# A change to a kernel

A Trainium2 kernel in Tile for eight cores. Each change is traced through the code before it is run; then its result is given, and at the end why.

## The inputs

From the reference program:

~~~python
D_MODEL = 1024
BATCH = 1
SEQ = 256
DEPTH = 2
HEAD_DIM = 64
MIX_WIDTH = D_MODEL
MOBA_HEADS = 6
MLSTM_HEADS = 4
SWA_Q_HEADS = 6
SWA_KV_HEADS = 2
MOBA_WIDTH = MOBA_HEADS * HEAD_DIM
MLSTM_WIDTH = MLSTM_HEADS * HEAD_DIM
SWA_Q_WIDTH = SWA_Q_HEADS * HEAD_DIM
SWA_KV_WIDTH = SWA_KV_HEADS * HEAD_DIM
MOBA_BLOCK = 256
MOBA_TOPK = 3
MOBA_Q_CHUNK = 64
MLSTM_CHUNK = 64
CONV_WIDTH = 4
SWA_WINDOW = 128
ROPE_THETA = 10000.0
D_FF = 4 * D_MODEL
NORM_EPS = 1e-6
IN_SPLITS = (MOBA_WIDTH, MOBA_WIDTH, MOBA_WIDTH, SWA_Q_WIDTH, SWA_KV_WIDTH, SWA_KV_WIDTH, 2 * MLSTM_WIDTH, MLSTM_WIDTH, MLSTM_WIDTH, MLSTM_HEADS, MLSTM_HEADS)
IN_WIDTH = sum(IN_SPLITS)
kernel_name = 'hybrid_moba_mlstm_swa_block'
_drawn_inputs = setup_float32
def setup_float32(seed: int = 0) -> dict:
    key = jax.random.key(0)
    ks = jax.random.split(key, 17)
    f32 = jnp.float32
    def nrm(k, shape, scale):
        return jax.random.normal(k, shape, f32) * scale
    return {
        'x': nrm(ks[0], (BATCH, SEQ, D_MODEL), 1.0),
        'ln1': 1.0 + nrm(ks[1], (DEPTH, D_MODEL), 0.02),
        'w_in': nrm(ks[2], (DEPTH, D_MODEL, IN_WIDTH), D_MODEL ** -0.5),
        'conv_w': nrm(ks[3], (DEPTH, CONV_WIDTH, 2 * MLSTM_WIDTH), CONV_WIDTH ** -0.5),
        'conv_b': nrm(ks[4], (DEPTH, 2 * MLSTM_WIDTH), 0.02),
        'igate_b': nrm(ks[5], (DEPTH, MLSTM_HEADS), 0.1),
        'fgate_b': jnp.linspace(3.0, 6.0, MLSTM_HEADS, dtype=f32)[None] + nrm(ks[6], (DEPTH, MLSTM_HEADS), 0.1),
        'mlstm_norm': 1.0 + nrm(ks[7], (DEPTH, MLSTM_HEADS, HEAD_DIM), 0.02),
        'moba_q_norm': 1.0 + nrm(ks[8], (DEPTH, HEAD_DIM), 0.02),
        'moba_k_norm': 1.0 + nrm(ks[9], (DEPTH, HEAD_DIM), 0.02),
        'swa_q_norm': 1.0 + nrm(ks[10], (DEPTH, HEAD_DIM), 0.02),
        'swa_k_norm': 1.0 + nrm(ks[11], (DEPTH, HEAD_DIM), 0.02),
        'swa_sinks': nrm(ks[12], (DEPTH, SWA_Q_HEADS), 1.0),
        'w_out': nrm(ks[13], (DEPTH, MIX_WIDTH, D_MODEL), MIX_WIDTH ** -0.5),
        'ln2': 1.0 + nrm(ks[14], (DEPTH, D_MODEL), 0.02),
        'w_up': nrm(ks[15], (DEPTH, D_MODEL, D_FF), D_MODEL ** -0.5),
        'w_down': nrm(ks[16], (DEPTH, D_FF, D_MODEL), D_FF ** -0.5),
    }
def setup_float32(seed=0):
    import zlib
    import numpy as np
    out = dict(_drawn_inputs(seed))
    spreads = {}
    factors = {'conv_b': 4.236,
     'igate_b': 64.0,
     'mlstm_norm': 4.718,
     'moba_q_norm': 8.0,
     'moba_k_norm': 8.0,
     'swa_q_norm': 8.0,
     'swa_k_norm': 8.0,
     'swa_sinks': 57.353}
    for name, (base, spread) in spreads.items():
        noise = np.random.default_rng([zlib.crc32(name.encode()), seed]).standard_normal(out[name].shape)
        drawn = base * np.exp(spread * noise) if base else spread * noise
        out[name] = __import__('jax').numpy.asarray(drawn.astype(out[name].dtype))
    for name, factor in factors.items():
        out[name] = (out[name] * factor).astype(out[name].dtype)
    return out
def setup_inputs():
    return {k: jnp.asarray(v).astype(jnp.bfloat16) for k, v in setup_float32(0).items()}
~~~

## The kernel

This version passes the check below. Parts that the changes do not touch are left out, as marked.

~~~python
import numpy as np
import ml_dtypes
from concourse import mybir
import concourse.bass as bass
BF = mybir.dt.bfloat16
F16 = mybir.dt.float16
F32 = mybir.dt.float32
ACT = mybir.ActivationFunctionType
ALU = mybir.AluOpType
AX = mybir.AxisListType
G = [list(range(8))]
NEG = -1.0e30
EPS = 1e-6
def input_shard_spec():
    cores = ("core_a", "core_b", "hbm")
    return {
        "w_out": (None, None, cores),
        "w_up": (None, None, cores),
        "w_down": (None, cores, None),
    }
def _consts():
    p = np.arange(128)[:, None]
# ... lines 23 to 34 left out
    rows = []
# ... lines 36 to 44 left out
def kernel(tc, ins, outs):
    nc = tc.nc
    out = outs[0]
    V, S, P, T, SY = nc.vector, nc.scalar, nc.gpsimd, nc.tensor, nc.sync
    pid = nc.partition_id()
    only = "this arm runs only on the cores whose index gives a value in this range"
# ... lines 51 to 54 left out
    ORD = tc.manual_schedule(engines={mybir.EngineType.SP, mybir.EngineType.PE})
    ORD.__enter__()
    def after(inst, target):
        tc.add_manual_dep(inst.ins, target.ins.name, mybir.DependencyInfo(mybir.DependencyClass.Sync, mybir.DependencyReason.DATA), reason="keep the DMA engines free for the exchange")
    with tc.sbuf_pool(name="cst", bufs=1) as cp, tc.sbuf_pool(name="act", bufs=1) as ap, tc.psum_pool(name="ps", bufs=7) as pp, tc.psum_pool(name="wps", bufs=1) as wp_:
        def ps(dt=F32):
            return pp.tile([128, 512 if dt == F32 else 1024], dt, tag="ps", name="ps")
        xn = cp.tile([128, 2, 1024], BF, name="xn")
        lnr = cp.tile([32, 128], BF, name="lnr")
        S.dma_start(out=lnr[0:16, :], in_=ins["ln1"].rearrange("l (k p) -> (l k) p", p=128))
        S.dma_start(out=lnr[16:32, :], in_=ins["ln2"].rearrange("l (k p) -> (l k) p", p=128))
# ... lines 66 to 68 left out
        w_in = [cp.tile([128, 8, 520], BF, name=f"w_in{l}") for l in range(2)]
        w_out = [cp.tile([128, 8, 128], BF, name=f"w_out{l}") for l in range(2)]
        w_up = [cp.tile([128, 8, 512], BF, name=f"w_up{l}") for l in range(2)]
        w_dn = [cp.tile([128, 4, 1024], BF, name=f"w_dn{l}") for l in range(2)]
        gnr = cp.tile([2, 2, 64], BF, name="gnr")
        snkb = cp.tile([128, 2, 2], BF, name="snkb")
        igb = cp.tile([128, 2, 2, 4], BF, name="igb")
        mln = cp.tile([128, 2, 4, 64], BF, name="mln")
        cwr = cp.tile([8, 2, 128], BF, name="cwr")
        cbr = cp.tile([2, 2, 128], BF, name="cbr")
        cst = cp.tile([128, 896], BF, name="cst")
        cossin = cst[:, 0:512].bitcast(F16)
        amask = cst[:, 512:896]
        def load_cst(l):
            if l == 0:
                SY.dma_start(out=cst[:], in_=d_cst[bass.ds(pid * 128, 128), :])
# ... lines 85 to 87 left out
            def ld(k0, k1, c0, c1, off):
                view = src[:, k0:k1, off:off + c1 - c0] if isinstance(off, int) else src[:, k0:k1, bass.ds(off, c1 - c0)]
                i = SY.dma_start(out=w[:, k0:k1, c0:c1], in_=view)
                if first is not None:
                    after(i, first)
# ... lines 93 to 132 left out
        def load_w_out(l, first=None):
            src = ins["w_out"][l]
            ds = [
                SY.dma_start(out=w_out[l][:, 0:3, :], in_=src[0:384, :].rearrange("(k p) n -> p k n", p=128)),
                SY.dma_start(out=w_out[l][:, 6:8, :], in_=src[384:640, :].rearrange("(k p) n -> p k n", p=128)),
                SY.dma_start(out=w_out[l][0:64, 3:6, :], in_=src[640:832, :].rearrange("(k p) n -> p k n", p=64)),
                SY.dma_start(out=w_out[l][64:128, 3:6, :], in_=src[832:1024, :].rearrange("(k p) n -> p k n", p=64)),
            ]
            if first is not None:
                for d in ds:
                    after(d, first)
        def load_ffn(l, first=None):
            for k in range(0, 8, 2):
                d = SY.dma_start(out=w_up[l][:, k:k + 2, :], in_=ins["w_up"][l, 128 * k:128 * (k + 2), :].rearrange("(k p) n -> p k n", p=128))
                if first is not None:
                    after(d, first)
            for k in range(4):
                d = SY.dma_start(out=w_dn[l][:, k, :], in_=ins["w_down"][l, 128 * k:128 * (k + 1), :])
                if first is not None:
                    after(d, first)
        load_w_out(0)
        load_ffn(0)
        ident32 = cp.tile([128, 128], F32, name="ident32")
        P.memset(ident32[:], 0.0)
        P.affine_select(out=ident32[:], in_=ident32[:], compare_op=ALU.not_equal, fill=1.0, base=0, pattern=[[-1, 128]], channel_multiplier=1)
        ident = cp.tile([128, 128], BF, name="ident")
        V.tensor_copy(ident[:], ident32[:])
        ident16 = cp.tile([128, 128], F16, name="ident16")
        V.tensor_copy(ident16[:], ident32[:])
        ones_bf = cp.tile([128, 128], BF, name="ones_bf")
        V.memset(ones_bf[:], 1.0)
        ones32 = cp.tile([128, 128], F32, name="ones32")
        V.memset(ones32[:], 1.0)
        triu32 = cp.tile([128, 128], F32, name="triu32")
        P.affine_select(out=triu32[:], in_=ones32[:], compare_op=ALU.is_ge, fill=0.0, base=0, pattern=[[1, 128]], channel_multiplier=-1)
        zero32 = cp.tile([128, 256], F32, name="zero32")
        P.memset(zero32[:], 0.0)
        xc = cp.tile([128, 2, 259], BF, name="xc")
        P.memset(xc[:, :, 0:3], 0.0)
        v1 = cp.tile([128, 2, 2, 65], BF, name="v1")
        P.memset(v1[:, :, :, 64:65], 1.0)
        epsc = cp.tile([128, 1], F32, name="epsc")
        V.memset(epsc[:], EPS)
        wz = cp.tile([128, 512], BF, name="wz")
        P.memset(wz[:], 0.0)
        wps = wp_.tile([128, 512], F32, tag="warm", name="warm")
        def warm(n):
            for _ in range(n):
                T.matmul(wps[:], lhsT=wz[:, 0:128], rhs=wz[:], start=True, stop=True)
        warm(9)
        pt = ps(BF)
        T.transpose(pt[:, 0:32], lnr[:, :], ident[0:32, 0:32])
        prm = cp.tile([128, 4, 8], F32, name="prm")
        V.tensor_copy(prm[:], pt[:, 0:32].rearrange("p (a k) -> p a k", a=4))
        gown = cp.tile([128, 4], F32, name="gown")
        V.tensor_copy(gown[:], prm[:, :, bass.ds(pid, 1)].rearrange("p a k -> p (a k)"))
        xsq = ap.tile([128, 1024], BF, name="xsq")
        ms = ap.tile([128, 2], F32, name="ms0")
        xh = cp.tile([128, 2, 1024], F16, name="xh")
        xsq1 = ap.tile([128, 1024], BF, name="xsq1")
        S.activation(xsq[:], xn[:, 0, :], ACT.Square, accum_out=ms[:, 0:1])
        V.scalar_tensor_tensor(xsq1[:], xn[:, 1, :], 1.0, xn[:, 1, :], op0=ALU.mult, op1=ALU.mult, accum_out=ms[:, 1:2])
        S.activation(ms[:], ms[:], ACT.Ln, scale=1.0 / 1024, bias=epsc[:])
        S.activation(ms[:], ms[:], ACT.Exp, scale=-0.5)
        for m in range(2):
            V.tensor_scalar(xh[:, m, :], xn[:, m, :], ms[:, m:m + 1], None, op0=ALU.mult)
        xT = cp.tile([128, 8, 256], F16, name="xT0")
        for k2 in range(0, 8, 2):
            pt = ps(F16)
            for k in range(2):
                for m in range(2):
                    T.transpose(pt[:, 256 * k + 128 * m:256 * k + 128 * m + 128], xh[:, m, 128 * (k2 + k):128 * (k2 + k + 1)], ident16[:])
            V.tensor_scalar(xT[:, k2, :], pt[:, 0:256], prm[:, 0, k2:k2 + 1], None, op0=ALU.mult)
            S.activation(xT[:, k2 + 1, :], pt[:, 256:512], ACT.Copy, scale=prm[:, 0, k2 + 1:k2 + 2])
        xo_ = ap.tile([128, 2, 128], BF, name="xo_")
        V.tensor_copy(xo_[:], xn[:, :, bass.ds(pid * 128, 128)])
        def exchange(src, sq_src, name, pre=0, post=8):
            dst = ap.tile([128, 8, 256], BF, name=name)
            rows = ap.tile([8, 256], F32, name=name + "st")
            mine = None
            if sq_src is not None:
                warm(pre)
                sq = ap.tile([128, 256], BF, name="sqo")
                S.activation(sq[:], sq_src, ACT.Square)
                st = ps()
                T.matmul(st[0:1, 0:256], lhsT=ones_bf[:, 0:1], rhs=sq[:], start=True, stop=True)
                mine = ap.tile([1, 256], F32, name="strow")
                S.copy(mine[:], st[0:1, 0:256])
            warm(post)
            with tc.collective(replica_groups=G, shared_outs=[dst[:]] + ([rows[:]] if mine is not None else []), sems=2) as cc:
                r0, r1 = cc.sems
                inc = cc.remote_dma_broadcast_einops(dst[:], src[:], remote_sem=r0, repeat="R p f -> S p R f")
                if mine is not None:
                    inc1 = cc.remote_dma_broadcast_einops(rows[:], mine[:], remote_sem=r1, repeat="R p f -> S (R p) f")
                cc.wait_inc(r0, inc, acquire=[dst[:]])
                if mine is not None:
                    cc.wait_inc(r1, inc1, acquire=[rows[:]])
            return dst, rows
        def alltoall(src, name):
            dst = ap.tile([128, 8, 256], BF, name=name)
            with tc.collective(replica_groups=G, shared_outs=[dst[:]], sems=1) as cc:
                (recv,) = cc.sems
                inc = cc.remote_dma_broadcast_einops(dst[:], src[:], remote_sem=recv, rearrange="R p S f -> S p R f")
                cc.wait_inc(recv, inc, acquire=[dst[:]])
            return dst
        def natural_ms(rows, name):
            t = ps()
            for m in range(2):
                T.matmul(t[:, m:m + 1], lhsT=rows[:, 128 * m:128 * m + 128], rhs=ones32[0:8, 0:1], start=True, stop=True)
            r = ap.tile([128, 2], F32, name=name)
            V.tensor_scalar(r[:], t[:, 0:2], 1.0 / 1024, EPS, op0=ALU.mult, op1=ALU.add)
            return r
        def power(dst, src, e, **kw):
            S.activation(dst, src, ACT.Ln, **kw)
            S.activation(dst, dst, ACT.Exp, scale=e)
        tab = cp.tile([128, 2, 2, 2, 256], F16, name="tab")
        am = cp.tile([128, 2, 2, 386], BF, name="am")
        gT_ = cp.tile([128, 2, 2, 2], F32, name="gT_")
        perm = cp.tile([128, 128], F16, name="perm")
        bones = cp.tile([128, 128], BF, name="bones")
        def attention_setup():
            swap = lambda t, i: t.rearrange("p (g s e) -> p g s e", s=2, e=32)[:, :, i, :]
            for i in range(2):
                V.tensor_copy(swap(perm[:], i), swap(ident16[:], 1 - i))
# ... lines 257 to 259 left out
            gd = ap.tile([2, 2, 2, 128], BF, name="gd")
            for q in range(2):
                V.tensor_copy(gd[:, q, 0, :].rearrange("p (h d) -> p h d", h=2), gnr[:, q, :].unsqueeze(1).to_broadcast([2, 2, 64]))
                for i in range(2):
                    V.tensor_copy(swap(gd[:, q, 1, :], i), swap(gd[:, q, 0, :], 1 - i))
            pt = ps(BF)
            for q in range(2):
                for i in range(2):
                    T.transpose(pt[:, 4 * q + 2 * i:4 * q + 2 * i + 2], gd[:, q, i, :], ident[0:2, 0:2])
            V.tensor_scalar(gT_[:, 0], pt[:, 0:4].rearrange("p (i l) -> p i l", i=2), 0.125, None, op0=ALU.mult)
            V.tensor_copy(gT_[:, 1], pt[:, 4:8].rearrange("p (i l) -> p i l", i=2))
            tables(0)
            V.tensor_copy(am[:, :, :, 0:128].rearrange("p l h s -> p (l h) s"), amask[:, 0:128].unsqueeze(1).to_broadcast([128, 4, 128]))
            V.tensor_copy(am[:, :, :, 129:385].rearrange("p l h s -> p (l h) s"), amask[:, 128:384].unsqueeze(1).to_broadcast([128, 4, 256]))
            for c in (128, 385):
                V.tensor_copy(am[:, :, :, c], snkb[:])
        def tables(l):
            for q in (1, 0):
                for i in range(2):
                    V.tensor_scalar(tab[:, l, q, i, :], cossin[:, 256 * i:256 * i + 256], gT_[:, q, i, l:l + 1], None, op0=ALU.mult)
        def replicated_rstd(rows, name):
            rep = ps()
            T.matmul(rep[:, 0:256], lhsT=ones32[0:8, :], rhs=rows[:], start=True, stop=True)
            rr = ap.tile([128, 256], F32, name=name)
            power(rr[:], rep[:, 0:256], -0.5, scale=1.0 / 1024, bias=epsc[:])
            return rr
        def natural_rstd(rows, name):
            t = ps()
            for m in range(2):
                T.matmul(t[:, m:m + 1], lhsT=rows[:, 128 * m:128 * m + 128], rhs=ones32[0:8, 0:1], start=True, stop=True)
            rs = ap.tile([128, 2], F32, name=name)
            power(rs[:], t[:, 0:2], -0.5, scale=1.0 / 1024, bias=epsc[:])
            return rs
        def attention(l, xT, rows, yT):
            W = w_in[l]
            if rows is not None:
                rr = replicated_rstd(rows, "rra")
                rs = natural_rstd(rows, "rsa")
            pq = [None, None]
            for q in (1, 0):
                t = ps()
                for k in range(8):
                    T.matmul(t[:, 0:256], lhsT=W[:, k, 128 * q:128 * q + 128], rhs=xT[:, k, :], start=(k == 0), stop=(k == 7))
                pq[q] = t
            pv = ps()
            def values(m):
                for k in range(8):
                    T.matmul(pv[:, 128 * m:128 * m + 128], lhsT=xT[:, k, 128 * m:128 * (m + 1)], rhs=W[:, k, 256:384], start=(k == 0), stop=(k == 7))
            if l == 0:
                values(0)
                values(1)
                attention_setup()
            qh = ap.tile([128, 2, 256], F16, name="qh")
            qs = ap.tile([128, 2, 256], BF, name="qs")
            ta = ap.tile([128, 2, 256], F16, name="ta")
            tb = ap.tile([128, 2, 256], F16, name="tb")
            ri = ap.tile([128, 2, 256], F16, name="ri")
            rl_ = ap.tile([128, 2, 256], F32, name="rl_")
            qT = ap.tile([128, 2, 256], F16, name="qT")
            for q in (1, 0):
                if rows is None:
                    S.copy(qh[:, q, :], pq[q][:, 0:256])
                else:
                    V.tensor_tensor(qh[:, q, :], pq[q][:, 0:256], rr[:], op=ALU.mult)
                rot = ps()
                T.matmul(rot[:, 0:256], lhsT=perm[:], rhs=qh[:, q, :], start=True, stop=True)
                V.tensor_tensor(qs[:, q, :], qh[:, q, :], qh[:, q, :], op=ALU.mult)
                sst = ps()
# ... lines 328 to 336 left out
            v = ap.tile([128, 2, 128], BF, name="v")
# ... lines 338 to 343 left out
            mx = ap.tile([128, 2, 2], F32, name="mx")
            den = ap.tile([128, 2, 2], F32, name="den")
# ... lines 346 to 353 left out
            for m in range(2):
                n = 128 * (m + 1)
                c = slice(129 * m, 129 * m + n + 1)
                p_ = ap.tile([128, 2, n + 1], BF, name=f"pr{m}")
                for h in range(2):
                    V.tensor_reduce(mx[:, m, h:h + 1], sp[h][:, c], axis=AX.X, op=ALU.max, negate=True)
                    S.activation(p_[:, h, :], sp[h][:, c], ACT.Exp, bias=mx[:, m, h:h + 1], accum_out=den[:, m, h:h + 1])
                pr.append(p_)
            for m in range(2):
                d_ = ap.tile([128, 2, 128], BF, name=f"dg{m}")
                for h in range(2):
                    V.reciprocal(den[:, m, h:h + 1], den[:, m, h:h + 1])
                    V.tensor_scalar(d_[:, h, :], ident[:], den[:, m, h:h + 1], None, op0=ALU.mult)
                dg.append(d_)
            for m in range(2):
                n = 128 * (m + 1)
                t = ps()
                for h in range(2):
                    for b in range(m + 1):
                        T.matmul(t[:, n * h + 128 * b:n * h + 128 * b + 128], lhsT=pr[m][:, h, 128 * b:128 * b + 128], rhs=dg[m][:, h, :], start=True, stop=True)
                p_ = ap.tile([128, 2, n], BF, name=f"pT{m}")
                if m == 0:
                    V.tensor_copy(p_[:], t[:, 0:256].rearrange("p (h s) -> p h s", h=2))
                else:
                    S.copy(p_[:, 0, :], t[:, 0:256])
                    V.tensor_copy(p_[:, 1, :], t[:, 256:512])
                pT.append(p_)
            yp = [ps(), ps()]
            for m in range(2):
                for h in range(2):
                    hs = slice(64 * h, 64 * h + 64)
                    for b in range(m + 1):
                        T.matmul(yp[m][hs, 0:128], lhsT=v[:, b, hs], rhs=pT[m][:, h, 128 * b:128 * b + 128], start=(b == 0), stop=(b == m))
                (V.tensor_copy if m else S.copy)(yT[:, 128 * m:128 * m + 128], yp[m][:, 0:128])
            warm(20)
            if l == 0:
                tables(1)
        dcv = cp.tile([128, 2, 8, 128], BF, name="dcv")
        cvc = cp.tile([128, 24], F32, name="cvc")
        c60 = cp.tile([128, 1], F32, name="c60")
        avg32 = cp.tile([128, 1], F32, name="avg32")
        lneps = cp.tile([128, 1], F32, name="lneps")
        def conv_diagonals(l):
            for q in range(2):
                for w in range(4):
                    V.tensor_scalar(dcv[:, l, 4 * q + w, :], ident[:], cvc[:, 8 * q + 4 * l + w:8 * q + 4 * l + w + 1], None, op0=ALU.mult)
        def sigmoid_of(dst, zc):
            S.activation(dst, zc, ACT.Exp, scale=-1.0)
            S.activation(dst, dst, ACT.Ln, scale=float(np.exp(60.0)), bias=1.0)
            S.activation(dst, dst, ACT.Exp, scale=-1.0)
        def mlstm_setup():
            pt = ps(BF)
            for q in range(2):
                T.transpose(pt[:, 8 * q:8 * q + 8], cwr[:, q, :], ident[0:8, 0:8])
                T.transpose(pt[:, 16 + 2 * q:18 + 2 * q], cbr[:, q, :], ident[0:2, 0:2])
            V.tensor_copy(cvc[:, 0:20], pt[:, 0:20])
            V.tensor_scalar(cvc[:, 20:24], pt[:, 16:20], 60.0, None, op0=ALU.add)
            V.memset(c60[:], 60.0)
            V.memset(avg32[:], 1.0 / 128)
            V.memset(lneps[:], float(np.log(EPS)))
            conv_diagonals(0)
        def mlstm(l, xT, rows, yT):
            W = w_in[l]
            hm = lambda t: t.rearrange("p (m h) -> p m h", m=2)
            if l == 0:
                mlstm_setup()
            order = tc.manual_schedule(engines={mybir.EngineType.DVE, mybir.EngineType.Activation})
            order.__enter__()
            rs = rr = None
            if rows is not None:
                rs = natural_rstd(rows, "rsm")
                rr = replicated_rstd(rows, "rrm")
            one = [1.0 if rs is None else rs[:, m:m + 1] for m in range(2)]
            vo = []
            for m in range(2):
                t = ps()
                for k in range(8):
                    T.matmul(t[:, 0:262], lhsT=xT[:, k, 128 * m:128 * (m + 1)], rhs=W[:, k, 256:518], start=(k == 0), stop=(k == 7))
                vo.append(t)
            pz = []
            def project(q):
                t = ps()
                for k in range(8):
                    T.matmul(t[:, 0:256], lhsT=W[:, k, 128 * q:128 * q + 128], rhs=xT[:, k, :], start=(k == 0), stop=(k == 7))
                pz.append(t)
            project(0)
            gt = ap.tile([128, 2, 2, 2], F32, name="gt")
            gb = igb[:, l, :, bass.ds(mj * 2, 2)]
            for m in range(2):
                V.scalar_tensor_tensor(gt[:, m], vo[m][:, 256:264].rearrange("p (g h) -> p g h", g=2)[:, :, 0:2],
                                       one[m], gb, op0=ALU.mult, op1=ALU.add)
            fa = ap.tile([128, 2, 2], F32, name="fa")
            lf = ap.tile([128, 2, 2], F32, name="lf")
            S.activation(fa[:], gt[:, :, 1, :], ACT.Abs)
            S.activation(fa[:], fa[:], ACT.Exp, scale=-1.0)
            S.activation(fa[:], fa[:], ACT.Ln, bias=1.0)
            def conv_in(q):
                if rr is None:
                    S.copy(xc[:, q, 3:259], pz[q][:, 0:256])
                else:
                    V.tensor_tensor(xc[:, q, 3:259], pz[q][:, 0:256], rr[:], op=ALU.mult)
            V.scalar_tensor_tensor(lf[:], gt[:, :, 1, :], 0.0, fa[:], op0=ALU.min, op1=ALU.subtract)
            conv_in(0)
            so = ap.tile([128, 2, 128], F32, name="so")
            for m in range(2):
                S.activation(so[:, m, :], vo[m][:, 128:256], ACT.Relu, scale=one[m], bias=c60[:])
            sigmoid_of(so[:], so[:])
            bp = ps()
            T.matmul(bp[:, 0:2], lhsT=triu32[:], rhs=lf[:, 0, :], start=True, stop=True)
            T.matmul(bp[:, 2:4], lhsT=ones32[:], rhs=lf[:, 0, :], start=True, stop=False)
            T.matmul(bp[:, 2:4], lhsT=triu32[:], rhs=lf[:, 1, :], start=False, stop=True)
            project(1)
            bn = ap.tile([128, 2, 2], F32, name="bn")
            an = ap.tile([128, 2, 2], F32, name="an")
            V.tensor_tensor(an[:], gt[:, :, 0, :], hm(bp[:, 0:4]), op=ALU.subtract)
            V.tensor_copy(bn[:], hm(bp[:, 0:4]))
            zs, ze, mr = [], [], []
            for q in range(2):
                z = ps()
                for w in range(4):
                    T.matmul(z[:, 0:256], lhsT=dcv[:, l, 4 * q + w, :], rhs=xc[:, q, w:w + 256], start=(w == 0), stop=(w == 3))
                zs.append(z)
                ze.append(ap.tile([128, 256], F32, name=f"ze{q}"))
                if q == 0:
                    conv_in(1)
                h = q
                ar = ps()
                for m in range(2):
                    T.matmul(ar[:, 128 * m:128 * m + 128], lhsT=an[:, m, h:h + 1].to_broadcast([128, 128]), rhs=ident32[:], start=True, stop=True)
                m_ = ap.tile([128, 256], F32, name=f"mr{h}")
                V.tensor_tensor_scan(m_[:], ar[:, 0:256], zero32[:], 0.0, op0=ALU.max, op1=ALU.max)
                mr.append(m_)
            cb = lambda q, o: cvc[:, 16 + 4 * o + 2 * q + l:17 + 4 * o + 2 * q + l]
            for q in range(2):
                S.activation(ze[q][:], zs[q][:, 0:256], ACT.Relu, bias=cb(q, 1))
                sigmoid_of(ze[q][:], ze[q][:])
            qk = ap.tile([128, 2, 256], BF, name="qk")
            wt = []
            for h in range(2):
                w_ = ap.tile([128, 384], F32, name=f"wt{h}")
                V.scalar_tensor_tensor(w_[:, 0:256], mr[h][:], an[:, 0, h:h + 1], amask[:, 0:256], op0=ALU.subtract, op1=ALU.max)
                V.scalar_tensor_tensor(w_[:, 256:384], mr[h][:, 128:256], an[:, 1, h:h + 1], amask[:, 256:384], op0=ALU.subtract, op1=ALU.max)
                wt.append(w_)
                V.scalar_tensor_tensor(qk[:, h, :], zs[h][:, 0:256], cb(h, 0), ze[h][:], op0=ALU.add, op1=ALU.mult)
            for h in range(2):
                S.activation(wt[h][:], wt[h][:], ACT.Exp, scale=-1.0)
                S.activation(v1[:, h, :, 0:64], vo[h][:, 0:128].rearrange("p (h d) -> p h d", h=2), ACT.Copy, scale=one[h])
            mp = ps()
            for h in range(2):
                for m in range(2):
                    T.matmul(mp[:, 2 * m + h:2 * m + h + 1], lhsT=mr[h][:, 128 * m:128 * (m + 1)], rhs=avg32[:], start=True, stop=True)
            sps = []
            for h in range(2):
                hs = slice(64 * h, 64 * h + 64)
                sp = ps()
                T.matmul(sp[:, 0:256], lhsT=qk[hs, 1, 0:128], rhs=qk[hs, 0, 0:256], start=True, stop=True)
                T.matmul(sp[:, 256:384], lhsT=qk[hs, 1, 128:256], rhs=qk[hs, 0, 128:256], start=True, stop=True)
                sps.append(sp)
            fl = ap.tile([128, 2, 2], F32, name="fl")
            V.tensor_tensor(fl[:], hm(mp[:, 0:4]), bn[:], op=ALU.add)
            V.tensor_scalar(fl[:], fl[:], -40.0, None, op0=ALU.max)
            S.activation(fl[:], fl[:], ACT.Exp, scale=-2.0, bias=lneps[:])
            gm = mln[:, l, bass.ds(mj * 2, 2), :]
            yn = ap.tile([128, 2, 2, 64], BF, name="yn")
            us, u2s, ugs, sss, dns, nvs = [], [], [], [], [], []
            for h in range(2):
                gT = ap.tile([128, 384], BF, name=f"gT{h}")
                V.scalar_tensor_tensor(gT[:], sps[h][:, 0:384], 0.125, wt[h][:], op0=ALU.mult, op1=ALU.mult)
                num = ps()
                nv = num[:, 0:130].rearrange("p (m e) -> p m e", m=2)
                T.matmul(nv[:, 0, :], lhsT=gT[:, 0:128], rhs=v1[:, 0, h, :], start=True, stop=True)
                T.matmul(nv[:, 1, :], lhsT=gT[:, 128:256], rhs=v1[:, 0, h, :], start=True, stop=False)
                T.matmul(nv[:, 1, :], lhsT=gT[:, 256:384], rhs=v1[:, 1, h, :], start=False, stop=True)
                nvs.append(nv)
                us.append(ap.tile([128, 2, 64], F32, name=f"u{h}"))
                u2s.append(ap.tile([128, 2, 64], F32, name=f"u2{h}"))
                ugs.append(ap.tile([128, 2, 64], F32, name=f"ug{h}"))
                sss.append(ap.tile([128, 2], F32, name=f"ssm{h}"))
                dns.append(ap.tile([128, 2], F32, name=f"dn{h}"))
            warm(9)
            def stage_a(h):
                V.tensor_tensor(us[h][:], nvs[h][:, :, 0:64], so[:, :, 64 * h:64 * h + 64], op=ALU.mult)
                S.activation(dns[h][:], nvs[h][:, :, 64], ACT.Square)
                S.activation(u2s[h][:], us[h][:], ACT.Square)
            def stage_b(h):
                V.scalar_tensor_tensor(dns[h][:], dns[h][:], EPS, fl[:, :, h], op0=ALU.mult, op1=ALU.max)
                V.tensor_reduce(sss[h][:], u2s[h][:], axis=AX.X, op=ALU.add)
                V.scalar_tensor_tensor(sss[h][:], sss[h][:], 1.0 / 64, dns[h][:], op0=ALU.mult, op1=ALU.add)
                power(sss[h][:], sss[h][:], -0.5)
            def stage_c(h):
                V.tensor_tensor(ugs[h][:], us[h][:], gm[:, h:h + 1, :].to_broadcast([128, 2, 64]), op=ALU.mult)
            def stage_d(h):
                V.tensor_tensor(yn[:, :, h, :], ugs[h][:], sss[h][:].unsqueeze(2).to_broadcast([128, 2, 64]), op=ALU.mult)
# ... lines 547 to 561 left out
        rows = None
        for l in range(2):
            yT = ap.tile([128, 256], BF, name=f"yT{l}")
# ... lines 565 to 568 left out
            if l == 0:
                pt = ps(BF)
                for m in range(2):
                    T.transpose(pt[:, 128 * m:128 * m + 128], xo_[:, m, :], ident[:])
                xown = cp.tile([128, 256], F32, name="xown0")
                V.tensor_copy(xown[:], pt[:, 0:256])
            yall, _ = exchange(yT, None, f"yall{l}", post=8)
            g2 = gown[:, 2 + l:3 + l]
            xg = ap.tile([128, 256], F32, name="xg")
            P.tensor_scalar(xg[:], xown[:], g2, None, op0=ALU.mult)
            xp = ps()
            for k in range(8):
                T.matmul(xp[:, 0:256], lhsT=w_out[l][:, k, :], rhs=yall[:, k, :], start=(k == 0), stop=(k == 7))
            x1b = ap.tile([128, 256], BF, name="x1b")
            V.scalar_tensor_tensor(x1b[:], xp[:, 0:256], g2, xg[:], op0=ALU.mult, op1=ALU.add)
            x1 = ap.tile([128, 256], F32, name="x1")
            V.tensor_tensor(x1[:], xp[:, 0:256], xown[:], op=ALU.add)
            x1T, srow = exchange(x1b, x1[:], f"x1T{l}", pre=4, post=7)
            hT = ap.tile([128, 4, 256], BF, name="hT")
            rl = ap.tile([128, 4, 256], BF, name="rl")
            for f in range(4):
                t = ps()
                for k in range(8):
                    T.matmul(t[:, 0:256], lhsT=w_up[l][:, k, 128 * f:128 * f + 128], rhs=x1T[:, k, :], start=(k == 0), stop=(k == 7))
                i = S.activation(rl[:, f, :], t[:, 0:256], ACT.Relu)
                V.tensor_tensor(hT[:, f, :], rl[:, f, :], rl[:, f, :], op=ALU.mult)
                if f == 0 and l == 0:
                    load_w_in(1, i)
                    load_w_out(1, i)
            pd = ap.tile([128, 8, 256], BF, name="pd")
            if l == 0:
                for j in range(8):
                    t = ps()
                    for f in range(4):
                        T.matmul(t[:, 0:256], lhsT=w_dn[l][:, f, 128 * j:128 * j + 128], rhs=hT[:, f, :], start=(f == 0), stop=(f == 3))
                    (V.tensor_copy if j % 2 else S.copy)(pd[:, j, :], t[:, 0:256])
                rep = ps()
                T.matmul(rep[:, 0:256], lhsT=ones32[0:8, :], rhs=srow[:], start=True, stop=True)
                r2 = ap.tile([128, 256], F32, name="r2")
                power(r2[:], rep[:, 0:256], -1.0, scale=1.0 / 1024, bias=epsc[:])
                warm(12)
                pa = alltoall(pd, f"pa{l}")
                g1 = gown[:, 1:2]
                r2g = ap.tile([128, 256], F32, name="r2g")
                P.tensor_scalar(r2g[:], r2[:], g1, None, op0=ALU.mult)
                x1g = ap.tile([128, 256], F32, name="x1g")
                P.tensor_scalar(x1g[:], x1[:], g1, None, op0=ALU.mult)
                t = ps()
                for k in range(8):
                    T.matmul(t[:, 0:256], lhsT=ident[:], rhs=pa[:, k, :], start=(k == 0), stop=(k == 7))
                xb = ap.tile([128, 256], BF, name="xb")
                xd = ap.tile([128, 256], F32, name="xd")
                V.tensor_tensor(xd[:], t[:, 0:256], r2g[:], op=ALU.mult)
                V.tensor_tensor(xb[:], xd[:], x1g[:], op=ALU.add)
                xe = ap.tile([128, 256], F32, name="xe")
                V.tensor_tensor(xe[:], t[:, 0:256], r2[:], op=ALU.mult)
                xown = cp.tile([128, 256], F32, name="xown1")
                V.tensor_tensor(xown[:], xe[:], x1[:], op=ALU.add)
                xT, rows = exchange(xb, xown[:], "xT1", pre=3, post=5)
                tick = ap.tile([1, 1], BF, name="tick")
                load_ffn(1, V.tensor_copy(tick[:], xT[0:1, 0, 0:1]))
            else:
                for m in range(2):
                    for n in range(2):
                        t = ps()
                        for f in range(4):
                            T.matmul(t[:, 0:512], lhsT=hT[:, f, 128 * m:128 * m + 128], rhs=w_dn[l][:, f, 512 * n:512 * n + 512], start=(f == 0), stop=(f == 3))
                        (V.tensor_copy if n else S.copy)(pd[:, 4 * n:4 * n + 4, 128 * m:128 * m + 128], t[:, 0:512].rearrange("p (j d) -> p j d", j=4))
                msf = natural_ms(srow, "msf")
                rs2 = ap.tile([128, 2], F32, name="rs2")
                V.reciprocal(rs2[:], msf[:])
                xnat = ap.tile([128, 2, 128], F32, name="xnat")
# ... lines 641 to 643 left out
                S.copy(xnat[:], xt[:, 0:256].rearrange("p (m d) -> p m d", m=2))
                warm(10)
                pa = alltoall(pd, f"pa{l}")
                t = ps()
                for k in range(8):
                    T.matmul(t[:, 0:256], lhsT=ident[:], rhs=pa[:, k, :], start=(k == 0), stop=(k == 7))
                yo = ap.tile([128, 2, 128], BF, name="yo")
                for m in range(2):
                    V.scalar_tensor_tensor(yo[:, m, :], t[:, 128 * m:128 * m + 128], rs2[:, m:m + 1], xnat[:, m, :], op0=ALU.mult, op1=ALU.add)
                og = ap.tile([128, 2, 1024], BF, name="og")
                with tc.collective(replica_groups=G, shared_outs=[og[:]], sems=1) as cc:
# ... lines 655 to 661 left out
~~~

## The check

Each version is built for the chip and then run in the instruction-level simulator with its race detector on. The run must end, and the outputs must be finite and agree with the reference within bounds. A version can fail by a data race, a semaphore race, a deadlock, NaN or inf, wrong values, a read of memory that it has not written, or a refusal by the build. The simulator fills memory that was never written with NaN and refuses most reads of bytes that still belong to an earlier tile. Tile gives a tile its slot at its first write; tiles of one tag take their slots in the order in which the code first writes them, while other ready work may be reordered; a deadlock over slots is found when the kernel is built.

## Change 1, to the kernel above

~~~diff
--- before.py
+++ after.py
@@ -208,7 +208,7 @@
         V.tensor_copy(xo_[:], xn[:, :, bass.ds(pid * 128, 128)])
         def exchange(src, sq_src, name, pre=0, post=8):
             dst = ap.tile([128, 8, 256], BF, name=name)
-            rows = ap.tile([8, 256], F32, name=name + "st")
+            rows = ap.tile([8, 256], BF, name=name + "st")
             mine = None
             if sq_src is not None:
                 warm(pre)
@@ -216,7 +216,7 @@
                 S.activation(sq[:], sq_src, ACT.Square)
                 st = ps()
                 T.matmul(st[0:1, 0:256], lhsT=ones_bf[:, 0:1], rhs=sq[:], start=True, stop=True)
-                mine = ap.tile([1, 256], F32, name="strow")
+                mine = ap.tile([1, 256], BF, name="strow")
                 S.copy(mine[:], st[0:1, 0:256])
             warm(post)
             with tc.collective(replica_groups=G, shared_outs=[dst[:]] + ([rows[:]] if mine is not None else []), sems=2) as cc:
@@ -238,7 +238,7 @@
         def natural_ms(rows, name):
             t = ps()
             for m in range(2):
-                T.matmul(t[:, m:m + 1], lhsT=rows[:, 128 * m:128 * m + 128], rhs=ones32[0:8, 0:1], start=True, stop=True)
+                T.matmul(t[:, m:m + 1], lhsT=rows[:, 128 * m:128 * m + 128], rhs=ones_bf[0:8, 0:1], start=True, stop=True)
             r = ap.tile([128, 2], F32, name=name)
             V.tensor_scalar(r[:], t[:, 0:2], 1.0 / 1024, EPS, op0=ALU.mult, op1=ALU.add)
             return r
@@ -279,14 +279,14 @@
                     V.tensor_scalar(tab[:, l, q, i, :], cossin[:, 256 * i:256 * i + 256], gT_[:, q, i, l:l + 1], None, op0=ALU.mult)
         def replicated_rstd(rows, name):
             rep = ps()
-            T.matmul(rep[:, 0:256], lhsT=ones32[0:8, :], rhs=rows[:], start=True, stop=True)
+            T.matmul(rep[:, 0:256], lhsT=ones_bf[0:8, :], rhs=rows[:], start=True, stop=True)
             rr = ap.tile([128, 256], F32, name=name)
             power(rr[:], rep[:, 0:256], -0.5, scale=1.0 / 1024, bias=epsc[:])
             return rr
         def natural_rstd(rows, name):
             t = ps()
             for m in range(2):
-                T.matmul(t[:, m:m + 1], lhsT=rows[:, 128 * m:128 * m + 128], rhs=ones32[0:8, 0:1], start=True, stop=True)
+                T.matmul(t[:, m:m + 1], lhsT=rows[:, 128 * m:128 * m + 128], rhs=ones_bf[0:8, 0:1], start=True, stop=True)
             rs = ap.tile([128, 2], F32, name=name)
             power(rs[:], t[:, 0:2], -0.5, scale=1.0 / 1024, bias=epsc[:])
             return rs
@@ -389,8 +389,7 @@
             if l == 0:
                 tables(1)
         dcv = cp.tile([128, 2, 8, 128], BF, name="dcv")
-        cvc = cp.tile([128, 24], F32, name="cvc")
-        c60 = cp.tile([128, 1], F32, name="c60")
+        cvc = cp.tile([128, 16], F32, name="cvc")
         avg32 = cp.tile([128, 1], F32, name="avg32")
         lneps = cp.tile([128, 1], F32, name="lneps")
         def conv_diagonals(l):
@@ -399,16 +398,13 @@
                     V.tensor_scalar(dcv[:, l, 4 * q + w, :], ident[:], cvc[:, 8 * q + 4 * l + w:8 * q + 4 * l + w + 1], None, op0=ALU.mult)
         def sigmoid_of(dst, zc):
             S.activation(dst, zc, ACT.Exp, scale=-1.0)
-            S.activation(dst, dst, ACT.Ln, scale=float(np.exp(60.0)), bias=1.0)
+            S.activation(dst, dst, ACT.Ln, bias=1.0)
             S.activation(dst, dst, ACT.Exp, scale=-1.0)
         def mlstm_setup():
             pt = ps(BF)
             for q in range(2):
                 T.transpose(pt[:, 8 * q:8 * q + 8], cwr[:, q, :], ident[0:8, 0:8])
-                T.transpose(pt[:, 16 + 2 * q:18 + 2 * q], cbr[:, q, :], ident[0:2, 0:2])
-            V.tensor_copy(cvc[:, 0:20], pt[:, 0:20])
-            V.tensor_scalar(cvc[:, 20:24], pt[:, 16:20], 60.0, None, op0=ALU.add)
-            V.memset(c60[:], 60.0)
+            V.tensor_copy(cvc[:], pt[:, 0:16])
             V.memset(avg32[:], 1.0 / 128)
             V.memset(lneps[:], float(np.log(EPS)))
             conv_diagonals(0)
@@ -424,23 +420,20 @@
                 rs = natural_rstd(rows, "rsm")
                 rr = replicated_rstd(rows, "rrm")
             one = [1.0 if rs is None else rs[:, m:m + 1] for m in range(2)]
-            vo = []
-            for m in range(2):
-                t = ps()
-                for k in range(8):
-                    T.matmul(t[:, 0:262], lhsT=xT[:, k, 128 * m:128 * (m + 1)], rhs=W[:, k, 256:518], start=(k == 0), stop=(k == 7))
-                vo.append(t)
+            pg = ps()
+            for m in range(2):
+                for k in range(8):
+                    T.matmul(pg[:, 6 * m:6 * m + 6], lhsT=xT[:, k, 128 * m:128 * (m + 1)], rhs=W[:, k, 512:518], start=(k == 0), stop=(k == 7))
             pz = []
-            def project(q):
+            for q in range(2):
                 t = ps()
                 for k in range(8):
                     T.matmul(t[:, 0:256], lhsT=W[:, k, 128 * q:128 * q + 128], rhs=xT[:, k, :], start=(k == 0), stop=(k == 7))
                 pz.append(t)
-            project(0)
             gt = ap.tile([128, 2, 2, 2], F32, name="gt")
             gb = igb[:, l, :, bass.ds(mj * 2, 2)]
             for m in range(2):
-                V.scalar_tensor_tensor(gt[:, m], vo[m][:, 256:264].rearrange("p (g h) -> p g h", g=2)[:, :, 0:2],
+                V.scalar_tensor_tensor(gt[:, m], pg[:, 6 * m:6 * m + 8].rearrange("p (g h) -> p g h", g=2)[:, :, 0:2],
                                        one[m], gb, op0=ALU.mult, op1=ALU.add)
             fa = ap.tile([128, 2, 2], F32, name="fa")
             lf = ap.tile([128, 2, 2], F32, name="lf")
@@ -452,57 +445,69 @@
                     S.copy(xc[:, q, 3:259], pz[q][:, 0:256])
                 else:
                     V.tensor_tensor(xc[:, q, 3:259], pz[q][:, 0:256], rr[:], op=ALU.mult)
+            conv_in(0)
             V.scalar_tensor_tensor(lf[:], gt[:, :, 1, :], 0.0, fa[:], op0=ALU.min, op1=ALU.subtract)
-            conv_in(0)
-            so = ap.tile([128, 2, 128], F32, name="so")
-            for m in range(2):
-                S.activation(so[:, m, :], vo[m][:, 128:256], ACT.Relu, scale=one[m], bias=c60[:])
-            sigmoid_of(so[:], so[:])
+            conv_in(1)
             bp = ps()
             T.matmul(bp[:, 0:2], lhsT=triu32[:], rhs=lf[:, 0, :], start=True, stop=True)
             T.matmul(bp[:, 2:4], lhsT=ones32[:], rhs=lf[:, 0, :], start=True, stop=False)
             T.matmul(bp[:, 2:4], lhsT=triu32[:], rhs=lf[:, 1, :], start=False, stop=True)
-            project(1)
             bn = ap.tile([128, 2, 2], F32, name="bn")
             an = ap.tile([128, 2, 2], F32, name="an")
             V.tensor_tensor(an[:], gt[:, :, 0, :], hm(bp[:, 0:4]), op=ALU.subtract)
             V.tensor_copy(bn[:], hm(bp[:, 0:4]))
-            zs, ze, mr = [], [], []
+            z = ps()
             for q in range(2):
-                z = ps()
+                zq = z[:, 256 * q:256 * q + 256]
                 for w in range(4):
-                    T.matmul(z[:, 0:256], lhsT=dcv[:, l, 4 * q + w, :], rhs=xc[:, q, w:w + 256], start=(w == 0), stop=(w == 3))
-                zs.append(z)
-                ze.append(ap.tile([128, 256], F32, name=f"ze{q}"))
-                if q == 0:
-                    conv_in(1)
-                h = q
+                    T.matmul(zq, lhsT=dcv[:, l, 4 * q + w, :], rhs=xc[:, q, w:w + 256], start=(w == 0), stop=False)
+                T.matmul(zq, lhsT=cbr[:, q, :], rhs=ident[0:2, l:l + 1].to_broadcast([2, 256]), start=False, stop=True)
+            ars = []
+            for h in range(2):
                 ar = ps()
                 for m in range(2):
                     T.matmul(ar[:, 128 * m:128 * m + 128], lhsT=an[:, m, h:h + 1].to_broadcast([128, 128]), rhs=ident32[:], start=True, stop=True)
+                ars.append(ar)
+            ze = ap.tile([128, 512], F32, name="ze")
+            V.tensor_scalar(ze[:], z[:], -60.0, None, op0=ALU.max)
+            sigmoid_of(ze[:], ze[:])
+            mr, wt = [], []
+            for h in range(2):
                 m_ = ap.tile([128, 256], F32, name=f"mr{h}")
-                V.tensor_tensor_scan(m_[:], ar[:, 0:256], zero32[:], 0.0, op0=ALU.max, op1=ALU.max)
+                V.tensor_tensor_scan(m_[:], ars[h][:, 0:256], zero32[:], 0.0, op0=ALU.max, op1=ALU.max)
                 mr.append(m_)
-            cb = lambda q, o: cvc[:, 16 + 4 * o + 2 * q + l:17 + 4 * o + 2 * q + l]
-            for q in range(2):
-                S.activation(ze[q][:], zs[q][:, 0:256], ACT.Relu, bias=cb(q, 1))
-                sigmoid_of(ze[q][:], ze[q][:])
+            vo = []
+            for m in range(2):
+                t = ps()
+                for k in range(8):
+                    T.matmul(t[:, 0:256], lhsT=xT[:, k, 128 * m:128 * (m + 1)], rhs=W[:, k, 256:512], start=(k == 0), stop=(k == 7))
+                vo.append(t)
+            for h in (1, 0):
+                w_ = ap.tile([128, 384], F32, name=f"wt{h}")
+                eng = V if h == 0 else P
+                if h == 0:
+                    V.scalar_tensor_tensor(w_[:, 0:256], mr[h][:], an[:, 0, h:h + 1], amask[:, 0:256], op0=ALU.subtract, op1=ALU.max)
+                    V.scalar_tensor_tensor(w_[:, 256:384], mr[h][:, 128:256], an[:, 1, h:h + 1], amask[:, 256:384], op0=ALU.subtract, op1=ALU.max)
+                else:
+                    P.scalar_tensor_tensor(w_[:, 0:256], mr[h][:], an[:, 0, h:h + 1], amask[:, 0:256], op0=ALU.subtract, op1=ALU.max)
+                    P.scalar_tensor_tensor(w_[:, 256:384], mr[h][:, 128:256], an[:, 1, h:h + 1], amask[:, 256:384], op0=ALU.subtract, op1=ALU.max)
+                wt.insert(0, w_)
+            S.activation(wt[0][:], wt[0][:], ACT.Exp, scale=-1.0)
+            S.activation(wt[1][:], wt[1][:], ACT.Exp, scale=-1.0)
             qk = ap.tile([128, 2, 256], BF, name="qk")
-            wt = []
-            for h in range(2):
-                w_ = ap.tile([128, 384], F32, name=f"wt{h}")
-                V.scalar_tensor_tensor(w_[:, 0:256], mr[h][:], an[:, 0, h:h + 1], amask[:, 0:256], op0=ALU.subtract, op1=ALU.max)
-                V.scalar_tensor_tensor(w_[:, 256:384], mr[h][:, 128:256], an[:, 1, h:h + 1], amask[:, 256:384], op0=ALU.subtract, op1=ALU.max)
-                wt.append(w_)
-                V.scalar_tensor_tensor(qk[:, h, :], zs[h][:, 0:256], cb(h, 0), ze[h][:], op0=ALU.add, op1=ALU.mult)
-            for h in range(2):
-                S.activation(wt[h][:], wt[h][:], ACT.Exp, scale=-1.0)
-                S.activation(v1[:, h, :, 0:64], vo[h][:, 0:128].rearrange("p (h d) -> p h d", h=2), ACT.Copy, scale=one[h])
+            V.tensor_tensor(qk[:].rearrange("p q t -> p (q t)"), z[:], ze[:], op=ALU.mult)
+            so = ap.tile([128, 2, 128], F32, name="so")
+            for m in range(2):
+                V.tensor_scalar(so[:, m, :], vo[m][:, 128:256], one[m], -60.0, op0=ALU.mult, op1=ALU.max)
+            sigmoid_of(so[:], so[:])
+            for m in range(2):
+                V.tensor_scalar(v1[:, m, :, 0:64], vo[m][:, 0:128].rearrange("p (h d) -> p h d", h=2), one[m], None, op0=ALU.mult)
             mp = ps()
             for h in range(2):
                 for m in range(2):
                     T.matmul(mp[:, 2 * m + h:2 * m + h + 1], lhsT=mr[h][:, 128 * m:128 * (m + 1)], rhs=avg32[:], start=True, stop=True)
             sps = []
+            warm(3)
             for h in range(2):
                 hs = slice(64 * h, 64 * h + 64)
                 sp = ps()
@@ -603,7 +608,7 @@
                         T.matmul(t[:, 0:256], lhsT=w_dn[l][:, f, 128 * j:128 * j + 128], rhs=hT[:, f, :], start=(f == 0), stop=(f == 3))
                     (V.tensor_copy if j % 2 else S.copy)(pd[:, j, :], t[:, 0:256])
                 rep = ps()
-                T.matmul(rep[:, 0:256], lhsT=ones32[0:8, :], rhs=srow[:], start=True, stop=True)
+                T.matmul(rep[:, 0:256], lhsT=ones_bf[0:8, :], rhs=srow[:], start=True, stop=True)
                 r2 = ap.tile([128, 256], F32, name="r2")
                 power(r2[:], rep[:, 0:256], -1.0, scale=1.0 / 1024, bias=epsc[:])
                 warm(12)
@@ -624,7 +629,7 @@
                 V.tensor_tensor(xe[:], t[:, 0:256], r2[:], op=ALU.mult)
                 xown = cp.tile([128, 256], F32, name="xown1")
                 V.tensor_tensor(xown[:], xe[:], x1[:], op=ALU.add)
-                xT, rows = exchange(xb, xown[:], "xT1", pre=3, post=5)
+                xT, rows = exchange(xb, xown[:], "xT1", pre=6, post=7)
                 tick = ap.tile([1, 1], BF, name="tick")
                 load_ffn(1, V.tensor_copy(tick[:], xT[0:1, 0, 0:1]))
             else:
~~~

### Trace

1. Hunks in diff order.
   - `exchange`: `rows` ([8, 256]) and `mine` ([1, 256]) go from F32 to BF.
   - `natural_ms`, `replicated_rstd`, `natural_rstd`: `ones32` becomes `ones_bf`.
   - `cvc` shrinks from 24 to 16 columns, and `c60` goes.
   - `sigmoid_of` loses its e^60 scale. `mlstm_setup` loses the bias transposes and two writes.
   - `mlstm` projections: a gate-only tile `pg`, both `pz` up front, `vo` later and 256 wide.
   - `mlstm` body: one shared `z` bank with a bias matmul, one `ze` of 512 columns, `wt[1]` on Pool, `so` and `v1` on VectorE, and `warm(3)`.
   - Layer 0 `rep` uses `ones_bf`. The `xT1` exchange takes pre=6, post=7.

2. Are any readers of the statistics left in F32?
   - Printed readers are `natural_ms(srow)`, `replicated_rstd(rows)`, `natural_rstd(rows)` and the layer 0 `rep` matmul. All four now pair BF `rows` with `ones_bf`, so no matmul mixes fp32 with bf16.
   - `ones_bf` is [128, 128] and memset to 1.0, so `ones_bf[0:8, :]` and `ones_bf[0:8, 0:1]` are written.
   - `mine` and `rows` are both BF, so the broadcast casts nothing. Per core it moves 256 × 2 = 512 bytes into one row of eight. `wait_inc(r1, inc1, ...)` takes the count that the broadcast call returned, so the smaller size breaks no constant.
   - Precision: each partial sum is rounded once to bf16, about 0.2 % relative at most. Eight are added in fp32 PSUM, and the -0.5 power halves the error to about 0.1 %. The activations beside them are already bf16. This closes as a small rounding, with no accumulation done in bf16.

3. Does any index reach past 16 columns of `cvc`? `conv_diagonals` reads 8q + 4l + w, at most 8 + 4 + 3 = 15. `V.tensor_copy(cvc[:], pt[:, 0:16])` fills all 16, and the two transposes write pt columns 0–7 and 8–15. The old readers of 16–23 were `cb(...)`, which is deleted, and `c60` had one reader, the deleted `Relu`.

4. Is the bias still correct?
   - The old transpose put `cbr[:, q, :]` into columns 16 + 2q + l, so the partition of `cbr` is the layer.
   - The new `lhsT=cbr[:, q, :]` is [2, 128], and `rhs=ident[0:2, l:l + 1].to_broadcast([2, 256])` is 1 in row l and 0 in the other. For l=0 the product is conv_b of layer 0 in every column; for l=1 it is layer 1.
   - Both operands are bf16, start at partition 0 and have K=2. The load of `cbr` is among the omitted lines, but the old transposes read the same bytes.

5. Do two groups sharing `z` harm each other?
   - For q=0, w=0 has start, w=1..3 add, and the bias matmul closes columns 0–255. Only then does q=1 start at columns 256–511.
   - In the Trainium skill's PSUM page, `first_mm` clears bits over the whole bank but not data. No q=0 matmul follows, so its sums stand. One bank is 512 fp32, which `z` fills exactly.
   - `pg` is alike: m=0 finishes columns 0–5 before m=1 starts columns 6–11.

6. Does the gate read touch unwritten PSUM?
   - `pg[:, 6 * m:6 * m + 8]` split by g=2 into fours and cut to 0:2 gives columns 0, 1, 4, 5 for m=0 and 6, 7, 10, 11 for m=1. All lie in 0–11; columns 12 and 13 are dropped by the cut.
   - Against W they are 512, 513, 516 and 517, as before.
   - The VectorE read of m=0 shares the bank with TensorE's m=1 writes, but Tile orders any same-bank pair of two engines within a tile. The same serialization covers `z`.

7. Is the sigmoid still finite?
   - Before: exp(-relu(z + 60)) times e^60 plus 1. Now: exp(-max(z, -60)) plus 1. Both give 1 + e^(-z), with the top at e^60, about 1.1e26, inside fp32.
   - After Ln and Exp the lower end is about e^-60. `so` likewise takes max(value × `one[m]`, -60).
   - The Ln argument's range is unchanged, so no new overflow appears.

8. Are the new VectorE operands legal?
   - `V.tensor_tensor(qk..., z[:], ze[:])` has one PSUM and one SBUF input, within the limit of one PSUM tensor input.
   - `V.tensor_scalar(ze[:], z[:], ...)` reads all 512 written columns.
   - `so` and `v1` read `vo[m][:, 128:256]` and `[:, 0:128]`, covered by the 256 columns of the new projection (W 256:512). `v1[..., 64:65]` keeps its memset, and index m replaces the old h, which had the same range and meaning.
   - `qk[:, q, :]` flattened matches the halves of `z`: queries first, keys second.

9. Is the Pool work legal and complete?
   - `P.scalar_tensor_tensor` takes `mr[1]`, the scalar `an[:, 0 or 1, 1:2]` and `amask`, all in SBUF. The skill bars GpSimd from PSUM only, and `an` and `mr` are SBUF tiles. The skill does not say whether this opcode builds on Pool; it lists ordinary elementwise work there as slow, not illegal. This stays a small risk.
   - Writes cover columns 0–255 and 256–383, the whole [128, 384] tile.
   - `wt.insert(0, w_)` runs with h=1 then h=0, leaving [wt0, wt1], so the readers `wt[h]` match.
   - The ACT Exp of `wt[1]` follows Pool through Tile's own dependency. The two Pool writes are disjoint.

10. Can seven `ps` slots deadlock with PE, VectorE and ACT all in program order?
    - First writes for l=0: pt, pg, pz0, pz1, bp, z, ar0, then ar1 eighth, vo0, vo1, mp, sps0, sps1, num0, num1.
    - ar1 needs one release. pt is freed by the `cvc` copy, which comes first on VectorE, and pg by the two `gt` ops. Neither waits on later PE work.
    - At vo1 the tiles that may still be held are z, ar0, ar1, vo0, vo1. pz0 and pz1 go after `conv_in`, bp after `an` and `bn`, all needed before ar0 or z could run.
    - mp needs both scans, which free ar0 and ar1. Then z, vo0, vo1, mp, sps0, sps1 are six, and num0 is the seventh. num0 waits for gT0, which on VectorE comes after qk, `so`, `v1` and `fl`, so z, vo and mp are free by then.
    - For l=1 the two statistics tiles come first and are freed by the ACT Ln reads ahead of `gt`.

11. Is there a cycle between ACT and VectorE? ACT runs sigmoid(ze), Exp wt0, Exp wt1, sigmoid(so). VectorE runs the ze max, the scans, wt0, qk, so. qk waits for sigmoid(ze), which waits only for the max. Exp wt1 waits for Pool, which waits for scan 1. sigmoid(so) waits for `so`, which waits for vo, and vo waits on PE for `an` only. In layer 1 `conv_in(1)` on VectorE precedes z's q=1 matmuls and needs only pz1 and `rr`. No edge points backward.

12. Remaining places. `xc` is rewritten in layer 1 after layer 0's convolution reads, an order Tile tracks. `warm(3)` and the new pre and post counts write `wps`, which nothing printed reads. `ze` takes the same 2 KiB as the two old tiles, and other tiles shrink. Lines 547–561 are omitted and unchanged.

13. Weighing. No fault was found in values, slots or ordering. The riskiest new access is the shared `z` bank, closed by the `stop=True` bias matmul of q=0 preceding q=1's start. Residual doubt lies in the Pool opcode and the bf16 statistics. The forecast is that the version passes.

Verdict before the run: it passes the check (chance of passing: 83 in 100).

### Result

The version was refused by the build.

~~~text
ValueError: I-560: Engine Pool is invalid for TensorScalarPtr instruction. Must be DVE. A scalar_tensor_tensor runs only on the Vector engine (DVE), and the compiler refuses the program. Use nc.vector.scalar_tensor_tensor
~~~

## Trying a fix

Step 9 left open whether this opcode builds on Pool; I-560 settles it. The two `P.scalar_tensor_tensor` lines for `wt1` are refused, because that instruction (TensorScalarPtr in the message) must be DVE. Both go to `V`, since every operand and write stays the same; no other printed Pool line uses it.

~~~diff
--- before.py
+++ after.py
@@ -490,6 +490,6 @@
                     V.scalar_tensor_tensor(w_[:, 256:384], mr[h][:, 128:256], an[:, 1, h:h + 1], amask[:, 256:384], op0=ALU.subtract, op1=ALU.max)
                 else:
-                    P.scalar_tensor_tensor(w_[:, 0:256], mr[h][:], an[:, 0, h:h + 1], amask[:, 0:256], op0=ALU.subtract, op1=ALU.max)
-                    P.scalar_tensor_tensor(w_[:, 256:384], mr[h][:, 128:256], an[:, 1, h:h + 1], amask[:, 256:384], op0=ALU.subtract, op1=ALU.max)
+                    V.scalar_tensor_tensor(w_[:, 0:256], mr[h][:], an[:, 0, h:h + 1], amask[:, 0:256], op0=ALU.subtract, op1=ALU.max)
+                    V.scalar_tensor_tensor(w_[:, 256:384], mr[h][:, 128:256], an[:, 1, h:h + 1], amask[:, 256:384], op0=ALU.subtract, op1=ALU.max)
                 wt.insert(0, w_)
             S.activation(wt[0][:], wt[0][:], ACT.Exp, scale=-1.0)
~~~

The kernel before the change built the same instructions on VectorE for both heads, so the refusal goes. In VectorE's fixed order `wt1` now follows the scans and precedes `wt0` and `qk`; it needs no later ACT or TensorE work, so no cycle arises, and no tile or slot is added. The build stopped early, so a fault in the bias matmul, the slots or the bf16 statistics may still be hidden. Chance of passing: 85 in 100.

The patched version passed the check.

The run confirms that, with both calls on `V`, the version builds, and that its values, slots and orders pass the check; the patched version was not run on a chip. The patch cures the fault for the check. It gives up the move of the two `wt1` calls to Pool, and leaves two identical branches and an unused `eng`. No printed line needs the same mend.

## Why change 1 failed

The deciding rule comes from the build: a `scalar_tensor_tensor` is accepted only on the Vector engine, whatever memory its operands lie in. Before the change the same calls, with the same operands for both heads, were issued through `V`, and that choice of engine protected them. The program was refused by the build, so its values and orders were not judged in a run.

On a chip. The build refuses this version, so no program exists and nothing reaches a chip.

The trace in hindsight. Step 9 went wrong. It reached the deciding line, checked that `mr[1]`, `an` and `amask` lie in SBUF, and left the opcode itself as "a small risk". Legality of memory carried most of the weight that legality of the instruction on that engine should have had.

The printed code gave a warning: in the kernel before the change every printed `scalar_tensor_tensor` is on `V`, while Pool's elementwise work is `P.tensor_scalar`, `P.memset` and `P.affine_select`. That pattern is a hint, not a proof; the rule itself appears in the message.

Three smaller statements are also too wide, though none bears on the refusal. Step 2 says that the -0.5 power halves the rounding error of the statistics. That holds for `replicated_rstd` and `natural_rstd`, but the layer 0 `rep` goes through `power(..., -1.0, ...)` and `natural_ms` feeds `V.reciprocal`, so there the error is not halved. The patched version keeps the bf16 statistics and stays within the bounds on these inputs.

Step 11 says that vo waits on PE for `an` only. In program order it also stands behind the `z` matmuls, which wait for both `conv_in` calls. Those calls come earlier on their engines, so the conclusion that no edge points backward still holds.

Step 10 says that `an` and `bn` are both needed before ar0 or z could run. ar0 reads `an` alone, and neither ar0 nor z reads `bn`, so bp may still be held at vo1. That makes six tiles at most, and the copy into `bn` stands ahead of the scans on VectorE, so bp is free before mp. The conclusion of step 10 still holds, and the patched version, which keeps the order of the `ps` tiles, was built without a deadlock.

To carry over. When a change moves an instruction from VectorE to Pool, check that Pool has that very instruction, apart from whether its operands are in SBUF; `scalar_tensor_tensor` is one that the build accepts only on the Vector engine.
